# A change to a kernel

A Trainium2 kernel in raw Bass. Each change is traced through the code before it is run; then its result is given, and at the end why.

## The inputs

From the reference program:

~~~python
D_MODEL = 1024
BATCH = 1
SEQ = 1024
DEPTH = 1
DEC_BATCH = 8
DEC_SEQ = 1
PAST_LEN = 2048
PAGE_SIZE = 128
HEAD_DIM = 64
N_HEADS_SB = 8
SB_WIDTH = N_HEADS_SB * HEAD_DIM
SB_BLOCK = 128
SB_BIAS_INIT = -6.0
DIL_CONFIGS = ((128, 1), (512, 4), (2048, 16))
N_DIL_GROUPS = len(DIL_CONFIGS)
HEADS_PER_GROUP = 4
DIL_GROUP_WIDTH = HEADS_PER_GROUP * HEAD_DIM
DIL_WIDTH = N_DIL_GROUPS * DIL_GROUP_WIDTH
IN_SPLITS = (SB_WIDTH,) * 3 + (DIL_WIDTH,) * 3 + (D_MODEL,) * 2
IN_WIDTH = sum(IN_SPLITS)
ROPE_THETA = 10000.0
RMS_EPS = 1e-6
N_EXPERTS = 64
N_EXPERT_GROUPS = 8
TOPK_GROUPS = 4
TOP_K = 8
D_EXPERT = 256
D_SHARED = 256
ROUTED_SCALE = 2.5
MOE_BLOCK_PROMPT = 128
MOE_BLOCK_SAMPLE = 8
kernel_name = 'hybrid_stickbreak_dilated_moe_step'
F32 = jnp.float32
_drawn_inputs = setup_inputs
def setup_inputs(seed: int = 0) -> dict:
    key = jax.random.key(seed)
    ks = iter(jax.random.split(key, 32))
    def nrm(shape, scale=1.0):
        return jax.random.normal(next(ks), shape, jnp.float32) * scale
    def gain(shape):
        return 1.0 + nrm(shape, 0.02)
    n_pages = PAST_LEN // PAGE_SIZE
    n_used = DEC_BATCH * n_pages
    n_pool = n_used + max(1, n_used // 4)
    inp = {}
    inp['x_prompt'] = nrm((BATCH, SEQ, D_MODEL))
    inp['x_sample'] = nrm((DEC_BATCH, DEC_SEQ, D_MODEL))
    inp['cache_sb_kv'] = nrm((DEPTH, n_pool, PAGE_SIZE, 2, N_HEADS_SB, HEAD_DIM))
    inp['page_table'] = jax.random.permutation(next(ks), n_pool)[:n_used].reshape(DEC_BATCH, n_pages).astype(jnp.int32)
    for g, (win, _) in enumerate(DIL_CONFIGS):
        inp['cache_win%d_kv' % g] = nrm((DEPTH, DEC_BATCH, min(win, PAST_LEN), 2, HEADS_PER_GROUP, HEAD_DIM))
    inp['norm1_g'] = gain((DEPTH, D_MODEL))
    inp['w_in'] = nrm((DEPTH, D_MODEL, IN_WIDTH), D_MODEL ** -0.5)
    inp['qn_g'] = gain((DEPTH, HEAD_DIM))
    inp['kn_g'] = gain((DEPTH, HEAD_DIM))
    inp['sb_bias'] = SB_BIAS_INIT + nrm((DEPTH, N_HEADS_SB), 0.1)
    inp['w_br_a'] = nrm((DEPTH, SB_WIDTH, D_MODEL), SB_WIDTH ** -0.5)
    inp['w_br_b'] = nrm((DEPTH, DIL_GROUP_WIDTH, D_MODEL), DIL_GROUP_WIDTH ** -0.5)
    inp['w_out'] = nrm((DEPTH, D_MODEL, D_MODEL), D_MODEL ** -0.5)
    inp['norm2_g'] = gain((DEPTH, D_MODEL))
    inp['w_router'] = nrm((DEPTH, D_MODEL, N_EXPERTS), D_MODEL ** -0.5)
    inp['router_bias'] = nrm((DEPTH, N_EXPERTS), 0.01)
    inp['w_e_gate'] = nrm((DEPTH, N_EXPERTS, D_MODEL, D_EXPERT), D_MODEL ** -0.5)
    inp['w_e_up'] = nrm((DEPTH, N_EXPERTS, D_MODEL, D_EXPERT), D_MODEL ** -0.5)
    inp['w_e_down'] = nrm((DEPTH, N_EXPERTS, D_EXPERT, D_MODEL), D_EXPERT ** -0.5)
    inp['w_s_gate'] = nrm((DEPTH, D_MODEL, D_SHARED), D_MODEL ** -0.5)
    inp['w_s_up'] = nrm((DEPTH, D_MODEL, D_SHARED), D_MODEL ** -0.5)
    inp['w_s_down'] = nrm((DEPTH, D_SHARED, D_MODEL), D_SHARED ** -0.5)
    return inp
def setup_inputs(seed=0):
    import zlib
    import numpy as np
    out = dict(_drawn_inputs(seed))
    spreads = {}
    factors = {'qn_g': 3.554, 'kn_g': 3.178}
    for name, (base, spread) in spreads.items():
        noise = np.random.default_rng([zlib.crc32(name.encode()), seed]).standard_normal(out[name].shape)
        drawn = base * np.exp(spread * noise) if base else spread * noise
        out[name] = __import__('jax').numpy.asarray(drawn.astype(out[name].dtype))
    for name, factor in factors.items():
        out[name] = (out[name] * factor).astype(out[name].dtype)
    return out
~~~

## The kernel

This version passes the check below. Parts that the changes do not touch are left out, as marked.

~~~python
import math
from contextlib import ExitStack
import numpy as np
import concourse.bass as bass
from concourse import mybir
ALU = mybir.AluOpType
ACT = mybir.ActivationFunctionType
F32 = mybir.dt.float32
F32R = mybir.dt.float32r
I32 = mybir.dt.int32
AX_X = mybir.AxisListType.X
P = 128
D = 1024
S = 1024
NS = 8
T = S + NS
NT = S // P + 1
# ... lines 18 to 20 left out
HD = 64
SBH = 8
SBW = SBH * HD
WIN = (128, 512, 2048)
DIL = (1, 4, 16)
NG = 3
GH = 4
GW = GH * HD
# ... lines 29 to 46 left out
def plan_projection():
    items = []
    for n in ORDER:
        width = 512 if n < 7 else 256
        for t in range(NT):
            items.append(dict(n=n, t=t, w=width, normed=3 <= n <= 5,
                              turned=n in (0, 1, 3, 4, 5) and t < NT - 1))
    return items
TURN_BASE = {0: 0, 1: 4, 3: 8, 4: 12, 5: 16}
def build(nc, a, o):
# ... lines 57 to 61 left out
    scratch = dict(
        ht=dram("ht_scratch", [P, KC * T]),
        samp=dram("samp_scratch", [NS, 3 * SBW + 3 * DW]),
        dv=dram("dv_scratch", [S, DW]),
# ... lines 66 to 75 left out
    with ExitStack() as ctx:
        sb = lambda name, shape, dt=F32: ctx.enter_context(nc.sbuf_tensor(name, shape, dt))
# ... lines 78 to 86 left out
        with ExitStack() as attention:
            turned = attention.enter_context(nc.sbuf_tensor("turned", [P, 20, S], F32))
            phase_project(nc, a, o, scratch, ident, turned)
# ... lines 90 to 92 left out
            phase_prompt_window(nc, a, o, scratch, ident, turned, odT)
            phase_stick(nc, a, o, scratch, ident, turned, oT)
            nc.clear_and_free_semaphores(held)
            nc.all_engine_barrier()
            phase_gate(nc, a, o, scratch, turned, oT, odT)
            phase_out(nc, a, o, scratch, ident, turned, scores)
            phase_route(nc, a, o, scratch, ident, turned, scores, expert_row, slot_info)
        phase_experts(nc, a, o, scratch, ident, expert_row, slot_info)
        phase_finish(nc, a, o, scratch)
def phase_project(nc, a, o, sc, ident, turned):
    (y_prompt, y_sample, sb_prompt, sb_sample, win0_p, win0_s, win1_p, win1_s, win2_p, win2_s) = o
    win_p, win_s = (win0_p, win1_p, win2_p), (win0_s, win1_s, win2_s)
    items = plan_projection()
    NI = len(items)
# ... lines 107 to 110 left out
    GP = 4
    NPC = NPAGES // GP
# ... lines 113 to 117 left out
    with ExitStack() as ctx:
        sb = lambda name, shape, dt=F32: ctx.enter_context(nc.sbuf_tensor(name, shape, dt))
        sem = sc["semaphore"]
        xin = turned[:, 8:10, :]
        h = turned[:, 10:12, :]
        raw = turned[:, 12:14, :]
        gain = turned[:, 14, :]
        junk = turned[:, 15, :]
        kbuf = turned[:, 8:12, :].rearrange("p (n b) (j d) -> p n (b j) d", n=NKB, d=SBW)
        prod = turned[:, 12:14, :].rearrange("p b (j d) -> p (b j) d", d=SBW)
        q = turned[:, 14, :].rearrange("p (n d) -> p n d", n=2)
        s_z = turned[:, 15, :].rearrange("p (s a h) -> p s a h", s=NS, h=SBH)
# ... lines 130 to 137 left out
        wraw = turned[:, 16:, :].rearrange("p a (b n) -> p (a b) n", n=512)
# ... lines 139 to 184 left out
        n_normed = [sum(x["normed"] for x in items[:i]) for i in range(NI + 1)]
        n_turned = [sum(x["turned"] for x in items[:i]) for i in range(NI + 1)]
# ... lines 187 to 196 left out
        def stores(i):
# ... lines 198 to 202 left out
            if n in (1, 2):
                dst = (sb_prompt[0, 0, r0:r0 + P, n - 1] if t < NT - 1 else sb_sample[0, :, 0, n - 1])
                out.append((dst.rearrange("s h d -> s (h d)"), 0, SBW))
            if n >= 3:
                for half in range(items[i]["w"] // GW):
                    part, g = divmod(2 * (n - 3) + half, NG)
                    if part == 0:
                        continue
                    if t == NT - 1:
                        out.append((win_s[g][0, :, WIN[g] - 1, part - 1].rearrange("s h d -> s (h d)"), half * GW, GW))
                        continue
                    if part == 2:
                        out.append((sc["dv"][r0:r0 + P, g * GW:(g + 1) * GW], half * GW, GW))
                    w0 = r0 - (S - min(WIN[g], S))
                    if w0 >= 0:
                        out.append((win_p[g][0, 0, w0:w0 + P, part - 1].rearrange("s h d -> s (h d)"), half * GW, GW))
            return out
        plan = [stores(i) for i in range(NI)]
        store_value = [16 * sum(len(plan[j]) for j in range(i % NSTAGE, i + 1, NSTAGE)) for i in range(NI)]
        with nc.Block() as block:
            @block.sync
            def _(sp):
# ... lines 225 to 228 left out
                def load_keys(n):
# ... lines 230 to 232 left out
                    if c == 0:
                        sp.dma_start(q[:, s % 2, :], sc["samp"][s:s + 1, 0:SBW].broadcast_to([P, SBW])).then_inc(q_in[s % 2], 16)
                    for j in range(GP):
                        pg = sp.value_load(pages[0:1, n * GP + j:n * GP + j + 1], min_val=0, max_val=n_pool - 1)
# ... lines 237 to 255 left out
                for i in range(NI):
# ... lines 257 to 272 left out
                    if i == C0 + NCH + 1:
                        sp.wait_ge(s_score_ready, NCH)
                        sp.dma_start(sc["sz"], turned[:, 15, :]).then_inc(sz_out, 16)
# ... lines 276 to 280 left out
            def _(pool):
                pool.memset(eps[:, :], EPS).then_inc(eps_set, 1)
                def low_w(u):
                    pool.wait_ge(w_hi_ready, u + 1)
                    pool.tensor_tensor(w_lo(u), w_raw(u), w_hi(u).bitcast(F32), ALU.subtract).then_inc(w_lo_ready, 1)
# ... lines 286 to 301 left out
            def _(act):
# ... lines 303 to 307 left out
                def split_w(u):
# ... lines 309 to 315 left out
                    act.activation(w_hi(u), w_raw(u), ACT.Copy).then_inc(w_hi_ready, 1)
# ... lines 317 to 322 left out
                def take_hT(t):
# ... lines 324 to 328 left out
                    act.activation(rawT(t), pH[:, :].rearrange("p (c t) -> p c t", t=P)[:, :, :m], ACT.Copy).then_inc(raw_ready, 1)
                    act.wait_ge(raw_ready, t + 1)
                    act.activation(hT_hi[:, :, t * P:t * P + m], rawT(t), ACT.Copy).then_inc(hi_ready, 1)
# ... lines 332 to 342 left out
                for i in range(NI + 3):
# ... lines 344 to 355 left out
                    if i < NI:
# ... lines 357 to 366 left out
                        act.activation(stage[:m, i % NSTAGE, :w], pP[:m, i % 4, :w], ACT.Copy, scale=scale).then_inc(stage_ready, 1)
# ... lines 368 to 373 left out
                    if j >= 0 and items[j]["turned"]:
# ... lines 375 to 380 left out
                        act.activation(turned[:, TURN_BASE[n]:TURN_BASE[n] + 4, t * P:(t + 1) * P],
                                       pT[:, n_turned[j] % 2, :].rearrange("p (c t) -> p c t", t=P),
                                       ACT.Copy).then_inc(turn_copied, 1)
            @block.vector
            def _(dve):
# ... lines 386 to 398 left out
                def take_low(t):
                    m = rows_of(t)
                    dve.wait_ge(hi_ready, t + 1)
                    dve.tensor_tensor(hT_lo[:, :, t * P:t * P + m], rawT(t),
                                      hT_hi[:, :, t * P:t * P + m].bitcast(F32), ALU.subtract).then_inc(lo_ready, 1)
                def norm(i):
# ... lines 405 to 426 left out
                    dve.tensor_tensor(x4[:, :, 0, :], A[:, :, 0, :], B[:, :, 0, :], ALU.subtract)
                    dve.tensor_tensor(x4[:, :, 1, :], A[:, :, 1, :], B[:, :, 1, :], ALU.add).then_inc(normed, 1)
                def score_keys(n):
# ... lines 430 to 432 left out
                    dve.wait_ge(k_in[n % NKB], 16 * GP * (n // NKB + 1))
                    if n:
                        dve.wait_ge(s_score_ready, n)
                    dve.tensor_tensor(prod, kbuf[:, n % NKB], q[:, s % 2, :].unsqueeze(1).broadcast_to([P, GP, SBW]),
                                      ALU.mult).then_inc(s_prod_ready, 1)
                    dve.wait_ge(s_prod_ready, n + 1)
                    dve.tensor_reduce(s_z[:, s, c * GP:(c + 1) * GP, :].rearrange("p a h -> p (a h)"),
# ... lines 440 to 458 left out
            def _(pe):
# ... lines 460 to 467 left out
                    last.then_inc(hT_psum, 1)
                pe.wait_ge(ident_in, 16)
                turn_h(0)
                turn_h(1)
                for i in range(NI + 2):
                    if i < NI:
                        t, w = items[i]["t"], items[i]["w"]
                        m = rows_of(t)
                        if i < NT:
                            pe.wait_ge(lo_ready, i + 1)
                        if i >= 4:
                            pe.wait_ge(stage_ready, i - 3)
                        for c in range(KC):
                            u = i // NT * KC + c
                            if t == 0:
                                pe.wait_ge(w_lo_ready, u + 1)
                            hi, lo = hT_hi[:, c, t * P:t * P + m], hT_lo[:, c, t * P:t * P + m]
                            pe.matmul(pP[:m, i % 4, :w], hi, w_hi(u), start=(c == 0), stop=False)
                            pe.matmul(pP[:m, i % 4, :w], hi, w_lo(u), start=False, stop=False)
                            last = pe.matmul(pP[:m, i % 4, :w], lo, w_hi(u), start=False, stop=(c == KC - 1))
                            if c == KC - 1:
                                last.then_inc(p_ready, 1)
                            elif t == NT - 1:
                                last.then_inc(w_used, 1)
                    if i + 2 < NT:
                        turn_h(i + 2)
                    j = i - 2
                    if j >= 0 and items[j]["turned"]:
                        if items[j]["normed"]:
                            pe.wait_ge(normed, n_normed[j + 1])
                        else:
                            pe.wait_ge(stage_ready, j + 1)
                        if n_turned[j] >= 2:
                            pe.wait_ge(turn_copied, n_turned[j] - 1)
                        for c in range(4):
                            last = pe.transpose(pT[:, n_turned[j] % 2, c * P:(c + 1) * P],
                                                stage[:, j % NSTAGE, c * P:(c + 1) * P], ident[:, :])
                        last.then_inc(turn_psum, 1)
def phase_stick(nc, a, o, sc, ident, turned, oT):
    QC = 512
    R = 2
    RZ = 3
    items = []
    for hp in range(SBH // 2):
        for c in range(S // QC):
            top = (c + 1) * QC // P - 1
            for kb in range(top, -1, -1):
                off = max(0, kb * P - c * QC)
                items.append(dict(hp=hp, c=c, kb=kb, off=off, first=kb == top, last=kb == 0, diag=kb * P >= c * QC,
# ... lines 517 to 525 stand in the diff
    FOLD, GATHER = VALUES[-1] + 1, VALUES[-1] + 2
    HH = SBH // 2
    HW = HH * HD
    TICKS = max(NI + 5, (NS - 1) * L + GATHER + 1)
    def at(i, step):
        s, rest = divmod(i - step, L)
        return s if rest == 0 and 0 <= s < NS else None
    pool_kv = a["cache_sb_kv"][0].rearrange("n p a h d -> n p a (h d)")
    n_pool = pool_kv.shape[0]
# ... lines 535 to 541 stand in the diff
        before = sb("before", [P, P])
        low = sb("low", [P, R, 2, QC])
# ... lines 544 to 551 stand in the diff
        s_soft = sb("s_soft", [P, 2, NPAGES + 2, SBH])
        s_span = sb("s_span", [P, 2, NPAGES + NPAGES // 2, SBH])
        s_after = sb("s_after", [P, NPAGES, SBH])
        s_logit = sb("s_logit", [P, NPAGES, SBH])
# ... lines 556 to 562 stand in the diff
        s_sums = pS[:, :NPAGES * SBH]
        s_out = pS[:, NPAGES * SBH:NPAGES * SBH + HW]
        s_cols = pS[:, NPAGES * SBH + HW:NPAGES * SBH + HW + NS * SBH // 2].rearrange("p (n s) -> p n s", s=NS)
        consts_in = sem("p_consts_in")
        v_in = sem("p_v_in")
        z_ready = sem("p_z_ready")
        low_ready = sem("p_low_ready")
        exp_ready = sem("p_exp_ready")
# ... lines 571 to 576 stand in the diff
        prob_masked = sem("p_prob_masked")
        pv_done = sem("p_pv_done")
        out_copied = sem("p_out_copied")
        pages_in = sem("s_pages2_in")
        z_in = sem("s_z_in")
        vs_in = [sem(f"s_v_in{i}") for i in range(NVB)]
        s_z_ready = sem("s_z_ready")
        s_low_ready = sem("s_low_ready")
        s_exp_ready = sem("s_exp_ready")
        s_ln_ready = sem("s_ln_ready")
        s_soft_ready = sem("s_soft_ready")
        s_zeros_set = sem("s_zeros_set")
        s_span_ready = sem("s_span_ready")
        s_after_ready = sem("s_after_ready")
        s_sums_ready = sem("s_sums_ready")
        s_logit_ready = sem("s_logit_ready")
        s_prob_ready = sem("s_prob_ready")
        s_v_used = sem("s_v_used")
        s_out_copied = sem("s_out_copied")
        s_mask_ready = sem("s_mask_ready")
        s_folded = sem("s_folded")
        s_gathered = sem("s_gathered")
        with nc.Block() as block:
            @block.sync
            def _(sp):
                sp.dma_start(pages[:, :], a["page_table"].rearrange("s (n a) -> a (s n)", a=1)).then_inc(pages_in, 16)
                sp.dma_start(bias[:, :], a["sb_bias"].broadcast_to([P, SBH])).then_inc(consts_in, 16)
                sp.dma_start(ntri[:, :], a["ntri"]).then_inc(consts_in, 16)
                sp.dma_start(nones[:, :], a["nones"]).then_inc(consts_in, 16)
                sp.dma_start(before[:, :], a["before"]).then_inc(consts_in, 16)
                sp.dma_start(v[:, :, :], o[2][0, 0, :, 1].rearrange("(t p) h d -> p t (h d)", p=P)).then_inc(v_in, 16)
                sp.dma_start(s_z[:, :, :, :].rearrange("p s a h -> p (s a h)"), sc["sz"]).then_inc(z_in, 16)
                sp.wait_ge(pages_in, 16)
                for m in range(NS * NPC):
                    if m >= NVB:
                        sp.wait_ge(s_v_used, m - NVB + 1)
                    for j in range(GP):
                        pg = sp.value_load(pages[0:1, m * GP + j:m * GP + j + 1], min_val=0, max_val=n_pool - 1)
                        sp.dma_start(vbuf[:, m % NVB, j, :], pool_kv[bass.ds(pg, 1), :, 1, :].rearrange("n p d -> (n p) d")).then_inc(vs_in[m % NVB], 16)
            @block.vector
            def _(dve):
                dve.wait_ge(consts_in, 64)
                dve.tensor_tensor(own_head[:, :], ident[:, 0:HH], ident[:, 32:32 + HH], ALU.add).then_inc(s_mask_ready, 1)
                for b in (2, 3):
                    dve.wait_ge(s_mask_ready, b - 1)
                    dve.tensor_tensor(own_head[:, :], own_head[:, :], ident[:, 32 * b:32 * b + HH], ALU.add).then_inc(s_mask_ready, 1)
                dve.wait_ge(s_mask_ready, 3)
                for i in range(-1, TICKS):
                    j = i - 1
                    if 0 <= j < NI:
# ... lines 627 to 633 stand in the diff
                                                            low[:, j % R, par, off:], ALU.add, ALU.max)
                        last.then_inc(soft_ready, 1)
                    j = i - 3
                    if 0 <= j < NI and items[j]["last"]:
                        it = items[j]
                        dve.wait_ge(pv_done, j + 1)
                        dve.tensor_copy(oT[:, it["hp"], it["c"] * QC:(it["c"] + 1) * QC], pO[:, :]).then_inc(out_copied, 1)
                    j = i + 1
                    if j < NI:
                        off, h = items[j]["off"], 2 * items[j]["hp"]
                        dve.wait_ge(z_ready, j + 1)
                        if j >= R:
                            dve.wait_ge(soft_ready, j - R + 1)
                        for par in range(2):
# ... lines 648 to 653 stand in the diff
                        if s == 0:
                            dve.wait_ge(z_in, 16)
                        dve.tensor_tensor(z, z, bias[:, :].unsqueeze(1).broadcast_to([P, NPAGES, SBH]), ALU.add).then_inc(s_z_ready, 1)
                        dve.wait_ge(s_z_ready, s + 1)
                        if s:
                            dve.wait_ge(s_soft_ready, s)
                        dve.tensor_scalar(s_low[:, :, :], z, 30.0, None, ALU.min).then_inc(s_low_ready, 1)
                    s = at(i, SOFT)
                    if s is not None:
                        dve.wait_ge(s_ln_ready, s + 1)
                        if s >= 2:
                            dve.wait_ge(s_sums_ready, s - 1)
                            dve.wait_ge(s_after_ready, s - 1)
                        dve.tensor_tensor(s_soft[:, s % 2, :NPAGES, :], s_low[:, :, :], s_z[:, s, :, :], ALU.max).then_inc(s_soft_ready, 1)
                    s = at(i, LOGIT)
                    if s is not None:
                        dve.wait_ge(s_sums_ready, s + 1)
                        if s:
                            dve.wait_ge(s_prob_ready, s)
                        dve.tensor_tensor(s_logit[:, :, :], s_sums.rearrange("p (a h) -> p a h", h=SBH), s_z[:, s, :, :],
                                          ALU.add).then_inc(s_logit_ready, 1)
                    s = at(i, FOLD)
                    if s is not None:
                        dve.wait_ge(s_v_used, NPC * (s + 1))
                        if s >= 2:
                            dve.wait_ge(s_gathered, s - 1)
                        dve.tensor_tensor(s_part[:, s % 2, :].rearrange("p (h d) -> p h d", d=HD), s_out.rearrange("p (h d) -> p h d", d=HD),
                                          own_head[:, :].unsqueeze(2).broadcast_to([P, HH, HD]), ALU.mult).then_inc(s_folded, 1)
                dve.wait_ge(s_gathered, NS)
                dve.tensor_copy(oT[:, :, S:T], s_cols).then_inc(s_out_copied, 1)
            @block.gpsimd
            def _(pool):
                pool.memset(s_soft[:, :, NPAGES:, :], 0.0)
                pool.memset(s_span[:, :, NPAGES:, :], 0.0).then_inc(s_zeros_set, 1)
                pool.memset(s_prob[:, :, :, :, :], 0.0).then_inc(s_zeros_set, 1)
                pool.memset(in_half[:, :], 0.0).then_inc(s_zeros_set, 1)
                pool.wait_ge(s_zeros_set, 3)
                for b in range(2):
                    pool.memset(in_half[64 * b:64 * b + 64, b:b + 1], 1.0).then_inc(s_zeros_set, 1)
                pool.wait_ge(consts_in, 64)
                for i in range(TICKS):
                    if i < NI:
                        it = items[i]
                        off, prev = it["off"], it["prev"]
                        pool.wait_ge(soft_ready, i + 1)
                        if it["diag"]:
                            d = soft[:, i % R, :, off:off + P]
                            pool.tensor_tensor(d, d, before[:, :].unsqueeze(1).broadcast_to([P, 2, P]), ALU.mult).then_inc(soft_masked, 1)
# ... lines 702 to 709 stand in the diff
                        if prev < QC:
                            pool.wait_ge(later_ready, i)
                            last = pool.tensor_tensor(dst[:, :, prev:], old[:, :, prev:], s_[:, :, prev:], ALU.add)
                        last.then_inc(later_ready, 1)
                    j = i - 1
                    if 0 <= j < NI and items[j]["diag"]:
                        pool.wait_ge(prob_ready, j + 1)
                        d = prob[:, j % R, :, items[j]["off"]:items[j]["off"] + P]
                        pool.tensor_tensor(d, d, before[:, :].unsqueeze(1).broadcast_to([P, 2, P]), ALU.mult).then_inc(prob_masked, 1)
                    s = at(i + 1, SOFT)
                    if s is not None:
                        pool.wait_ge(s_soft_ready, s + 1)
                        page_sp = s_soft[:, s % 2]
                        pool.tensor_tensor(s_span[:, 0, :NPAGES, :], page_sp[:, 1:NPAGES + 1, :], page_sp[:, 2:NPAGES + 2, :], ALU.add).then_inc(s_span_ready, 1)
                        pool.wait_ge(s_span_ready, 3 * s + 1)
                        pool.tensor_tensor(s_span[:, 1, :NPAGES, :], s_span[:, 0, :NPAGES, :], s_span[:, 0, 2:NPAGES + 2, :], ALU.add).then_inc(s_span_ready, 1)
                        pool.wait_ge(s_span_ready, 3 * s + 2)
                        pool.tensor_tensor(s_span[:, 0, :NPAGES, :], s_span[:, 1, :NPAGES, :], s_span[:, 1, 4:NPAGES + 4, :], ALU.add).then_inc(s_span_ready, 1)
                        pool.wait_ge(s_span_ready, 3 * s + 3)
                        if s:
                            pool.wait_ge(s_sums_ready, s)
                            pool.wait_ge(s_after_ready, s)
                        pool.tensor_tensor(s_after[:, :, :], s_span[:, 0, :NPAGES, :], s_span[:, 0, 8:NPAGES + 8, :], ALU.add).then_inc(s_after_ready, 1)
            @block.scalar
# ... lines 734 to 739 stand in the diff
                    if 0 <= j < NI:
                        off, h = items[j]["off"], 2 * items[j]["hp"]
                        act.wait_ge(sums_ready, j + 1)
                        if j >= R:
                            act.wait_ge(pv_done, j - R + 1)
                        for par in range(2):
                            last = act.activation(prob[:, j % R, par, off:], pZ[:, j % RZ, par, off:], ACT.Exp, bias=bias[:, h + par:h + par + 1])
                        last.then_inc(prob_ready, 1)
                    if 0 <= i < NI:
# ... lines 749 to 754 stand in the diff
                        if s >= 2:
                            act.wait_ge(s_v_used, NPC * (s - 1))
                        act.activation(s_prob[:, s % 2, :, :, :HH], s_logit[:, :, :].rearrange("p a (b h) -> p a b h", h=HH), ACT.Exp).then_inc(s_prob_ready, 1)
                    s = at(i, LN)
                    if s is not None:
                        act.wait_ge(s_low_ready, s + 1)
                        act.activation(s_low[:, :, :], s_low[:, :, :], ACT.Exp).then_inc(s_exp_ready, 1)
                    if 0 <= i < NI:
                        off = items[i]["off"]
                        act.wait_ge(exp_ready, i + 1)
                        act.activation(low[:, i % R, :, off:], low[:, i % R, :, off:], ACT.Ln, bias=1.0).then_inc(ln_ready, 1)
                    if s is not None:
                        act.wait_ge(s_exp_ready, s + 1)
                        act.activation(s_low[:, :, :], s_low[:, :, :], ACT.Ln, bias=1.0).then_inc(s_ln_ready, 1)
# ... lines 769 to 774 stand in the diff
                    j = i - 3
                    if 0 <= j < NI:
                        it = items[j]
                        off = it["off"]
                        pe.wait_ge(prob_ready, j + 1)
                        if it["diag"]:
                            pe.wait_ge(prob_masked, n_diag[j + 1])
                        n = it["hp"] * (S // QC) + it["c"]
                        if it["first"] and n:
                            pe.wait_ge(out_copied, n)
                        for par in range(2):
                            last = pe.matmul(pO[64 * par:64 * par + 64, off:], v[:, it["kb"], (2 * it["hp"] + par) * HD:(2 * it["hp"] + par + 1) * HD],
                                             prob[:, j % R, par, off:], start=it["first"], stop=it["last"], skip_group_check=True)
                        last.then_inc(pv_done, 1)
                    j = i + 1
                    if j < NI:
                        it = items[j]
                        if j >= RZ:
                            pe.wait_ge(prob_ready, j - RZ + 1)
                        for par in range(2):
                            b = 64 * par
                            last = pe.matmul(pZ[:, j % RZ, par, it["off"]:], turned[b:b + 64, 4 + it["hp"], it["kb"] * P:(it["kb"] + 1) * P],
                                             turned[b:b + 64, it["hp"], it["c"] * QC + it["off"]:(it["c"] + 1) * QC],
                                             start=True, stop=True, skip_group_check=True)
                        last.then_inc(z_ready, 1)
                    j = i - 1
# ... lines 801 to 816 stand in the diff
                        pe.wait_ge(s_folded, s + 1)
                        for hp in range(SBH // 2):
                            last = pe.matmul(s_cols[:, hp, s:s + 1], s_part[:, s % 2, (hp % 2) * P:(hp % 2 + 1) * P], in_half[:, hp // 2:hp // 2 + 1],
                                             start=True, stop=True, skip_group_check=True)
                        last.then_inc(s_gathered, 1)
                    for c in range(NPC):
                        s = at(i, VALUES[c])
                        if s is not None:
                            m = s * NPC + c
                            if c == 0:
                                pe.wait_ge(s_prob_ready, s + 1)
                            pe.wait_ge(vs_in[m % NVB], 16 * GP * (m // NVB + 1))
                            for j in range(GP):
                                for b in range(2):
                                    tile = 2 * b + j % 2
                                    last = pe.matmul(s_out[32 * tile:32 * tile + 32, :],
                                                     s_prob[:, s % 2, c * GP + j, b, :],
                                                     vbuf[:, m % NVB, j, b * HW:(b + 1) * HW],
                                                     start=(c == 0 and j < 2), stop=(c == NPC - 1 and j >= 2), skip_group_check=True)
                            last.then_inc(s_v_used, 1)
                    s = at(i, SUMS)
                    if s is not None:
                        pe.wait_ge(s_soft_ready, s + 1)
                        if s:
                            pe.wait_ge(s_logit_ready, s)
                        pe.wait_ge(s_after_ready, s + 1)
                        pe.matmul(s_sums, ntri[:, :], s_soft[:, s % 2, :NPAGES, :].rearrange("p a h -> p (a h)"), start=True, stop=False)
                        last = pe.matmul(s_sums, nones[:, :], s_after[:, :, :].rearrange("p a h -> p (a h)"), start=False, stop=True)
                        last.then_inc(s_sums_ready, 1)
def phase_sample_window(nc, a, o, sc, ident):
    NR = NS * NG * GH
    caches = (a["cache_win0_kv"], a["cache_win1_kv"], a["cache_win2_kv"])
    Q0, K0, V0 = 3 * SBW, 3 * SBW + DW, 3 * SBW + 2 * DW
    with ExitStack() as ctx:
        sb = lambda name, shape, dt=F32: ctx.enter_context(nc.sbuf_tensor(name, shape, dt))
        sem = sc["semaphore"]
        kv = sb("kv_win", [P, NS, NG, 2 * GW])
        q = sb("q_win", [P, NS, DW])
        new = sb("new_rows", [NS, 3 * DW])
        prod = sb("prod_win", [P, 2, GW])
        prodn = sb("prod_new", [NS, DW])
        z = sb("z_win", [P, NR])
        znew = sb("z_new", [NS, NG * GH])
        zt = sb("z_turned", [NR, P + 1])
        mde = sb("mde", [NR, 3])
        nmax = sb("nmax", [NR, 1])
        mden = sb("mden", [NS, NG * GH, 3])
        em = sb("em", [P, NS, NG * GH, NS])
        vnew = sb("v_new_part", [NS, NG, GW])
# ... lines 866 to 890 left out
        with nc.Block() as block:
            @block.sync
            def _(sp):
# ... lines 894 to 909 left out
                for g in range(NG):
                    sp.dma_start(sc["od"][g, S:T, :], packed[:, g, :]).then_inc(packed_out, 16)
# ... lines 912 to 977 left out
def phase_prompt_window(nc, a, o, sc, ident, turned, odT):
    STEP = [min(d, S // P) for d in DIL]
    items = []
    for g in range(NG):
        for r in range(STEP[g]):
            for b in range(S // STEP[g] // P):
                items.append(dict(g=g, r=r, b=b, nk=2 if b else 1))
    NI = len(items)
# ... lines 986 to 994 left out
    with ExitStack() as ctx:
        sb = lambda name, shape, dt=F32: ctx.enter_context(nc.sbuf_tensor(name, shape, dt))
        sem = sc["semaphore"]
# ... lines 998 to 1009 left out
        part = sb("part", [P, NG, GW])
# ... lines 1011 to 1032 left out
        v_value = [16 * sum(items[j]["nk"] for j in range(i % 3, i + 1, 3)) for i in range(NI)]
        out_value = [16 * (i // PR + 1) for i in range(NI)]
        with nc.Block() as block:
            @block.sync
            def _(sp):
                sp.dma_start(band[:, :], a["band"]).then_inc(consts_in, 16)
                sp.dma_start(pairs[:, :], a["pairs"]).then_inc(consts_in, 16)
                for i in range(NI + 3):
# ... lines 1041 to 1049 left out
                    if j >= 0:
                        it = items[j]
                        sp.wait_ge(packed_ready, j + 1)
                        sp.dma_start(token_rows(sc["od"][it["g"], :S, :], it, it["b"]), packed[:, j % PR, :]).then_inc(packed_out[j % PR], 16)
# ... lines 1054 to 1061 left out
            def _(pe):
                for i in range(-1, NI + 2):
                    if i + 1 < NI:
# ... lines 1065 to 1068 left out
                        for h in range(GH):
                            b = 64 * (h % 2)
                            qt = tokens(turned[b:b + 64, 8 + 2 * g + h // 2, :], it, it["b"], 1)
                            kt = tokens(turned[b:b + 64, 14 + 2 * g + h // 2, :], it, it["b"] - nk + 1, nk)
# ... lines 1073 to 1105 left out
            def _(act):
                for i in range(NI + 1):
# ... lines 1108 to 1117 left out
                    if j >= 0:
# ... lines 1119 to 1122 left out
                        act.activation(eT[:, j % 2, :GH * nk * P], pT[:, :GH * nk * P], ACT.Copy).then_inc(eT_ready, 1)
                for t in range(NT + 1):
# ... lines 1125 to 1128 left out
                    if t >= 1:
# ... lines 1130 to 1132 left out
                        act.activation(odT[:, :, u * P:u * P + m], pO[:, u % 2, :2 * P].rearrange("p (c t) -> p c t", c=2)[:, :, :m],
                                       ACT.Copy).then_inc(odT_ready, 1)
            @block.vector
            def _(dve):
# ... lines 1137 to 1165 left out
                for t in range(NT):
# ... lines 1167 to 1171 left out
                    dve.tensor_tensor(wg[:m, :, :], cb[:, :, GW:GW + GH], top[:m, :].unsqueeze(1).broadcast_to([m, NG, GH]), ALU.subtract).then_inc(wg_sub, 1)
# ... lines 1173 to 1178 left out
                    for g in range(NG):
                        last = dve.tensor_tensor(part[:m, g, :].rearrange("p (h d) -> p h d", d=HD), cb[:, g, :GW].rearrange("p (h d) -> p h d", d=HD),
# ... lines 1181 to 1184 left out
                    chain(dve.tensor_tensor(part[:m, 0, :], part[:m, 0, :], part[:m, 1, :], ALU.add))
                    dve.tensor_tensor(mixed[:m, t % 2, :], part[:m, 0, :], part[:m, 2, :], ALU.add).then_inc(mixed_ready, 1)
def phase_gate(nc, a, o, sc, turned, oT, odT):
    caches, win_s = (a["cache_win0_kv"], a["cache_win1_kv"], a["cache_win2_kv"]), (o[5], o[7], o[9])
    NC = T // 3
    G0 = 3 * SBW + 3 * DW
    flat = turned[:, :, :].rearrange("p a b -> p (a b)")
    mixT = flat[:, KC * T:2 * KC * T].rearrange("p (c t) -> p c t", c=KC)
    w_view = a["w_in"][0].rearrange("(p c) n -> p c n", c=KC)
    NI = KC * 3
# ... lines 1195 to 1197 left out
    with ExitStack() as ctx:
        sb = lambda name, shape, dt=F32: ctx.enter_context(nc.sbuf_tensor(name, shape, dt))
        sem = sc["semaphore"]
# ... lines 1201 to 1206 left out
        A1, B1 = SBW // P * D, SBW // P * D + GW // P * D
# ... lines 1208 to 1225 left out
        with nc.Block() as block:
# ... lines 1227 to 1250 left out
            def _(pe):
                for i in range(NI):
# ... lines 1253 to 1272 left out
                    for k, (w, x, nk) in enumerate(((wa, oT, SBW // P), (wb, odT, GW // P))):
# ... lines 1274 to 1278 left out
            def _(act):
                def split(m):
# ... lines 1281 to 1283 left out
                    act.activation(w_hi[:, m % RW], w_raw[:, m % RW], ACT.Copy).then_inc(w_hi_ready, 1)
                def split_h(piece):
                    n, c0, c1 = PIECES[piece]
                    act.wait_ge(h_in[piece], 16)
                    act.activation(hT_hi[:, c0:c1, n * NC:(n + 1) * NC], h_raw[:, n, c0:c1, :], ACT.Copy).then_inc(h_hi_ready, 1)
# ... lines 1289 to 1314 left out
            def _(dve):
                def low(m):
                    dve.wait_ge(w_hi_ready, m + 1)
                    dve.tensor_tensor(w_lo[:, m % RW], w_raw[:, m % RW], w_hi[:, m % RW].bitcast(F32), ALU.subtract).then_inc(w_lo_ready, 1)
                def low_h(piece):
                    n, c0, c1 = PIECES[piece]
                    dve.wait_ge(h_hi_ready, piece + 1)
                    dve.tensor_tensor(hT_lo[:, c0:c1, n * NC:(n + 1) * NC], h_raw[:, n, c0:c1, :],
                                      hT_hi[:, c0:c1, n * NC:(n + 1) * NC].bitcast(F32), ALU.subtract).then_inc(h_lo_ready, 1)
# ... lines 1324 to 1346 left out
def phase_out(nc, a, o, sc, ident, turned, scores):
    flat = turned[:, :, :].rearrange("p a b -> p (a b)")
    h2T = flat[:, :KC * T].rearrange("p (c t) -> p c t", c=KC)
    mixT = flat[:, KC * T:2 * KC * T].rearrange("p (c t) -> p c t", c=KC)
    with ExitStack() as ctx:
        sb = lambda name, shape, dt=F32: ctx.enter_context(nc.sbuf_tensor(name, shape, dt))
        sem = sc["semaphore"]
# ... lines 1354 to 1383 left out
        with nc.Block() as block:
# ... lines 1385 to 1444 left out
            def _(act):
                act.wait_ge(set_up, 3)
                for t in range(NT + 1):
# ... lines 1448 to 1453 left out
                    if t >= 1:
# ... lines 1455 to 1457 left out
                        act.activation(h2T[:, :, u * P:u * P + m], pT[:, :].rearrange("p (c t) -> p c t", t=P)[:, :, :m], ACT.Copy).then_inc(h2T_ready, 1)
# ... lines 1459 to 1483 left out
def phase_route(nc, a, o, sc, ident, turned, scores, expert_row, slot_info):
# ... lines 1485 to 1488 left out
    h2T = turned[:, :, :].rearrange("p a b -> p (a b)")[:, :KC * T].rearrange("p (c t) -> p c t", c=KC)
    with ExitStack() as ctx:
        sb = lambda name, shape, dt=F32: ctx.enter_context(nc.sbuf_tensor(name, shape, dt))
        sem = sc["semaphore"]
        rbias = sb("rbias", [P, E])
        before = sb("before_r", [P, P])
        ones = sb("ones_r", [P, P])
        earlier = sb("earlier", [P, EG, EG])
# ... lines 1497 to 1544 left out
        x12 = turned[:, :, :].rearrange("p a b -> p (a b)")[:, KC * T:KC * T + 4 * D].rearrange("p (n r d) -> p n r d", n=2, d=D)
# ... lines 1546 to 1574 left out
        with nc.Block() as block:
# ... lines 1576 to 1625 left out
            def _(act):
                for i in range(NGU):
# ... lines 1628 to 1634 left out
                    act.activation(up[:, i % 2, :], pG[:, i % 2, 1, :NC], ACT.Copy).then_inc(silu_ready, 1)
# ... lines 1636 to 1677 left out
            def _(dve):
# ... lines 1679 to 1720 left out
                chain(dve.scalar_tensor_tensor(wsum[:, :], wsum[:, :], 1.0, valid[:, :], ALU.add, ALU.subtract))
# ... lines 1722 to 1743 left out
                chain(dve.tensor_tensor(begin[:, :], end[:, :], nblk[:, :], ALU.subtract))
# ... lines 1745 to 1784 left out
def phase_experts(nc, a, o, sc, ident, expert_row, slot_info):
# ... lines 1786 to 1795 left out
    with ExitStack() as ctx:
        sb = lambda name, shape, dt=F32: ctx.enter_context(nc.sbuf_tensor(name, shape, dt))
        sem = sc["semaphore"]
# ... lines 1799 to 1835 left out
        with nc.Block() as block:
# ... lines 1837 to 1894 left out
            def _(pe):
# ... lines 1896 to 1942 left out
                def body(it, which):
                    for j in range(U):
                        gate_up(it, j, which != "last" or j < U - 1)
                        if which != "first" or j > 0:
# ... lines 1947 to 1949 left out
                body(0, "first")
# ... lines 1951 to 1956 left out
            def _(act):
                def w_high(it, j):
# ... lines 1959 to 1962 left out
                    act.activation(whi[:, r, :], w[:, r, 2, :], ACT.Copy).then_inc(whi_ready, 1)
# ... lines 1964 to 1967 left out
                def hid_high(it, j):
# ... lines 1969 to 1972 left out
                    act.activation(hhi[:, r, :, :], hid[:, r, :, :P], ACT.Copy).then_inc(hhi_ready, 1)
                def put(it, j):
# ... lines 1975 to 1978 left out
                    act.activation(y[:, :], pY[:, :], ACT.Copy, scale=scale[:, j % 2, 2:3]).then_inc(y_copied, 1)
                    act.activation(y_tail[:, :], pQ[:, :QW], ACT.Copy, scale=scale[:, j % 2, 3:4]).then_inc(y_copied, 1)
                def body(it, which):
                    for j in range(U):
# ... lines 1983 to 1985 left out
                        if which != "first" or j > 0:
                            put(it, j - 1)
                body(0, "first")
# ... lines 1989 to 1993 left out
            def _(dve):
# ... lines 1995 to 2004 left out
                def w_low(it, j):
# ... lines 2006 to 2009 left out
                    dve.tensor_tensor(wlo[:, r, :], w[:, r, 2, :], whi[:, r, :].bitcast(F32), ALU.subtract).then_inc(wlo_ready, 1)
                def gate(it, j):
# ... lines 2012 to 2018 left out
                    dve.tensor_tensor(hlo[:, r, :, :], hid[:, r, :, :P], hhi[:, r, :, :].bitcast(F32), ALU.subtract).then_inc(hlo_ready, 1)
# ... lines 2020 to 2031 left out
                body(0, "first")
# ... lines 2033 to 2036 left out
def phase_finish(nc, a, o, sc):
    sem = sc["semaphore"]
    copied = sem("c_copied")
    with nc.Block() as block:
        @block.sync
        def _(sp):
            sp.dma_start(o[0][0].rearrange("(p n) d -> p (n d)", p=P), sc["x2"][:S, :].rearrange("(p n) d -> p (n d)", p=P)).then_inc(copied, 16)
            sp.dma_start(o[1][:, 0], sc["x2"][S:T, :]).then_inc(copied, 16)
# ... lines 2045 to 2048 left out
_OUTS = ([(1, S, D), (NS, 1, D), (1, 1, S, 2, SBH, HD), (1, NS, 1, 2, SBH, HD)]
         + [s for w in WIN for s in ((1, 1, min(w, S), 2, GH, HD), (1, NS, w, 2, GH, HD))])
def shape_constants():
# ... lines 2052 to 2054 left out
    c["ntri"] = -(i >= j).astype(np.float32)
    c["nones"] = -np.ones((P, P), np.float32)
# ... lines 2057 to 2067 left out
    share = DIL[2] // (S // P)
# ... lines 2069 to 2072 left out
    pos[:S] = np.arange(S)
    pos[S:] = PAST
# ... lines 2075 to 2092 left out
~~~

## The check

Each version is built for the chip and then run in the instruction-level simulator with its race detector on. The run must end, and the outputs must be finite and agree with the reference within bounds. A version can fail by a data race, a semaphore race, a deadlock, NaN or inf, wrong values, a read of memory that it has not written, or a refusal by the build. The simulator fills memory that was never written with NaN and refuses most reads of bytes that still belong to an earlier tile.

## Change 1, to the kernel above

~~~diff
--- before.py
+++ after.py
@@ -517,9 +517,10 @@
                                   prev=min(QC, off + P) if kb * P >= c * QC else 0))
     NI = len(items)
     n_diag = [sum(x["diag"] for x in items[:i]) for i in range(NI + 1)]
+    n_kept = [sum(not x["last"] for x in items[:i]) for i in range(NI + 1)]
     GP = 4
     NPC = NPAGES // GP
-    NVB = 4
+    NVB = 3
     L = 5
     LOW, LN, SOFT, SUMS, LOGIT, PROB = 1, 2, 3, 4, 5, 6
     VALUES = [6, 7, 8, 9]
@@ -535,7 +536,7 @@
     with ExitStack() as ctx:
         sb = lambda name, shape, dt=F32: ctx.enter_context(nc.sbuf_tensor(name, shape, dt))
         sem = sc["semaphore"]
-        v = sb("v_rows", [P, S // P, SBW])
+        spare = turned[:, 8:, :].rearrange("p a b -> p (a b)")
         bias = sb("bias", [P, SBH])
         ntri = sb("ntri", [P, P])
         nones = sb("nones", [P, P])
@@ -544,8 +545,15 @@
         soft = sb("soft", [P, R, 2, QC])
         later = sb("later", [P, 2, 2, QC])
         prob = sb("prob", [P, R, 2, QC])
-        spare = turned[:, 8:, :].rearrange("p a b -> p (a b)")
-        vbuf = sb("vbuf", [P, NVB, GP, SBW])
+        soft_hi = sb("soft_hi", [P, R, 2, QC], F32R)
+        soft_lo = sb("soft_lo", [P, R, 2, QC], F32R)
+        later_hi = sb("later_hi", [P, 2, 2, QC], F32R)
+        later_lo = sb("later_lo", [P, 2, 2, QC], F32R)
+        ntri_r = sb("ntri_r", [P, P], F32R)
+        nones_r = sb("nones_r", [P, P], F32R)
+        VW = NVB * GP * SBW
+        vbuf = spare[:, :VW].rearrange("p (n j d) -> p n j d", n=NVB, j=GP)
+        v = spare[:, VW:VW + S // P * SBW].rearrange("p (t d) -> p t d", d=SBW)
         pages = sb("pages2", [1, NS * NPAGES], I32)
         s_z = sb("s_z", [P, NS, NPAGES, SBH])
         s_low = sb("s_low", [P, NPAGES, SBH])
@@ -556,7 +564,7 @@
         s_prob = sb("s_prob", [P, 2, NPAGES, 2, 32])
         own_head = sb("own_head", [P, HH])
         in_half = sb("in_half", [P, 2])
-        s_part = spare[:, :2 * HW].rearrange("p (n d) -> p n d", n=2)
+        s_part = spare[:, VW + S // P * SBW:VW + S // P * SBW + 2 * HW].rearrange("p (n d) -> p n d", n=2)
         pZ = ctx.enter_context(nc.psum_tensor("pZ", [P, RZ, 2, QC], F32))
         pO = ctx.enter_context(nc.psum_tensor("pO", [P, QC], F32))
         pS = ctx.enter_context(nc.psum_tensor("pS", [P, 512], F32))
@@ -571,6 +579,11 @@
         ln_ready = sem("p_ln_ready")
         soft_ready = sem("p_soft_ready")
         soft_masked = sem("p_soft_masked")
+        soft_hi_ready = sem("p_soft_hi_ready")
+        soft_lo_ready = sem("p_soft_lo_ready")
+        later_hi_ready = sem("p_later_hi_ready")
+        later_lo_ready = sem("p_later_lo_ready")
+        signs_ready = sem("p_signs_ready")
         later_ready = sem("p_later_ready")
         sums_ready = sem("p_sums_ready")
         prob_ready = sem("p_prob_ready")
@@ -627,7 +640,6 @@
                         off, h = items[j]["off"], 2 * items[j]["hp"]
                         dve.wait_ge(ln_ready, j + 1)
                         if j >= R:
-                            dve.wait_ge(sums_ready, j - R + 1)
                             dve.wait_ge(later_ready, j - R + 1)
                         for par in range(2):
                             last = dve.scalar_tensor_tensor(soft[:, j % R, par, off:], pZ[:, j % RZ, par, off:], bias[:, h + par:h + par + 1],
@@ -648,6 +660,22 @@
                             last = dve.tensor_scalar(low[:, j % R, par, off:], pZ[:, j % RZ, par, off:], bias[:, h + par:h + par + 1], 30.0,
                                                      ALU.add, ALU.min)
                         last.then_inc(low_ready, 1)
+                    j = i - 1
+                    if 0 <= j < NI:
+                        it = items[j]
+                        off = it["off"]
+                        dve.wait_ge(soft_hi_ready, j + 1)
+                        if j >= R:
+                            dve.wait_ge(sums_ready, j - R + 1)
+                        dve.tensor_tensor(soft_lo[:, j % R, :, off:], soft[:, j % R, :, off:], soft_hi[:, j % R, :, off:].bitcast(F32),
+                                          ALU.subtract).then_inc(soft_lo_ready, 1)
+                        if not it["last"]:
+                            kk = it["kb"] % 2
+                            dve.wait_ge(later_ready, j + 1)
+                            dve.tensor_copy(later_hi[:, kk, :, off:], later[:, kk, :, off:]).then_inc(later_hi_ready, 1)
+                            dve.wait_ge(later_hi_ready, n_kept[j + 1])
+                            dve.tensor_tensor(later_lo[:, kk, :, off:], later[:, kk, :, off:], later_hi[:, kk, :, off:].bitcast(F32),
+                                              ALU.subtract).then_inc(later_lo_ready, 1)
                     s = at(i, LOW)
                     if s is not None:
                         z = s_z[:, s, :, :]
@@ -702,8 +730,8 @@
                             pool.wait_ge(soft_masked, n_diag[i + 1])
                         kk = it["kb"] % 2
                         dst, old, s_ = later[:, kk], later[:, 1 - kk], soft[:, i % R]
-                        if i:
-                            pool.wait_ge(sums_ready, i)
+                        if n_kept[max(0, i - 1)]:
+                            pool.wait_ge(later_lo_ready, n_kept[i - 1])
                         last = None
                         if prev > off:
                             last = pool.tensor_copy(dst[:, :, off:prev], s_[:, :, off:prev])
@@ -734,6 +762,8 @@
             def _(act):
                 act.wait_ge(consts_in, 64)
                 act.preload_act_table_set("natural_log_exp_and_others")
+                act.activation(ntri_r[:, :], ntri[:, :], ACT.Copy).then_inc(signs_ready, 1)
+                act.activation(nones_r[:, :], nones[:, :], ACT.Copy).then_inc(signs_ready, 1)
                 act.wait_ge(s_zeros_set, 3)
                 for i in range(-1, TICKS):
                     j = i - 2
@@ -749,6 +779,15 @@
                         off = items[i]["off"]
                         act.wait_ge(low_ready, i + 1)
                         act.activation(low[:, i % R, :, off:], low[:, i % R, :, off:], ACT.Exp).then_inc(exp_ready, 1)
+                    j = i - 1
+                    if 0 <= j < NI:
+                        off = items[j]["off"]
+                        act.wait_ge(soft_ready, j + 1)
+                        if items[j]["diag"]:
+                            act.wait_ge(soft_masked, n_diag[j + 1])
+                        if j >= R:
+                            act.wait_ge(sums_ready, j - R + 1)
+                        act.activation(soft_hi[:, j % R, :, off:], soft[:, j % R, :, off:], ACT.Copy).then_inc(soft_hi_ready, 1)
                     s = at(i, PROB)
                     if s is not None:
                         act.wait_ge(s_logit_ready, s + 1)
@@ -769,6 +808,7 @@
             @block.tensor
             def _(pe):
                 pe.wait_ge(consts_in, 64)
+                pe.wait_ge(signs_ready, 2)
                 pe.wait_ge(s_zeros_set, 5)
                 pe.wait_ge(v_in, 16)
                 for i in range(-1, TICKS):
@@ -801,16 +841,17 @@
                     if 0 <= j < NI:
                         it = items[j]
                         off, prev = it["off"], it["prev"]
-                        pe.wait_ge(soft_ready, j + 1)
-                        if it["diag"]:
-                            pe.wait_ge(soft_masked, n_diag[j + 1])
+                        if not it["first"] and prev < QC:
+                            pe.wait_ge(soft_ready, j + 1)
+                            pe.wait_ge(later_lo_ready, n_kept[j])
+                            for par in range(2):
+                                for part in (later_hi, later_lo):
+                                    pe.matmul(pZ[:, j % RZ, par, prev:], nones_r[:, :], part[:, 1 - it["kb"] % 2, par, prev:],
+                                              start=False, stop=True, skip_group_check=True)
+                        pe.wait_ge(soft_lo_ready, j + 1)
                         for par in range(2):
-                            last = pe.matmul(pZ[:, j % RZ, par, off:], ntri[:, :], soft[:, j % R, par, off:], start=False, stop=True, skip_group_check=True)
-                        if not it["first"] and prev < QC:
-                            pe.wait_ge(later_ready, j)
-                            for par in range(2):
-                                last = pe.matmul(pZ[:, j % RZ, par, prev:], nones[:, :], later[:, 1 - it["kb"] % 2, par, prev:],
-                                                 start=False, stop=True, skip_group_check=True)
+                            for part in (soft_hi, soft_lo):
+                                last = pe.matmul(pZ[:, j % RZ, par, off:], ntri_r[:, :], part[:, j % R, par, off:], start=False, stop=True, skip_group_check=True)
                         last.then_inc(sums_ready, 1)
                     s = at(i, GATHER)
                     if s is not None:
~~~

### Trace

1. Hunks in order.
- `n_kept` counts items that are not `last`; `NVB` goes 4 to 3.
- `v` and `vbuf` become views of `turned[:, 8:, :]`, and `s_part`, already one, moves behind them.
- New F32R buffers: `soft_hi/lo`, `later_hi/lo`, `ntri_r`, `nones_r`.
- Five new semaphores.
- DVE's `soft` write loses its `sums_ready` wait.
- DVE gains `soft_lo`, `later_hi`, `later_lo`.
- Pool's `sums_ready` wait becomes `later_lo_ready`.
- ACT gains two constant copies and `soft_hi`.
- PE waits `signs_ready` and feeds split operands into `pZ`, with the `later` part first.

2. Space in `spare`. It is 12*1024 = 12288 words. `VW` = 3*4*512 = 6144, so `vbuf` is 0..6143. `v` is 8*512 = 4096 words, 6144..10239. `s_part` is 2*256 words, 10240..10751. They are disjoint and inside. Scores read `turned[b:b+64, it["hp"]]` and `4 + it["hp"]`, slots 0..7 only, so nothing live is overlaid in this phase. As separate allocations, 16 KiB and 32 KiB go; 4*8 KiB plus 1 KiB come. SBUF use falls.

3. Can the early DMAs into `spare` meet reads of the window phase (`turned[..., 8 + ...]`, `14 + ...`)? Those are PE reads inside an earlier `nc.Block`. Stack-allocated buffers of that phase are reused by the stick phase's first DMAs in the old code too, which only works if the block end orders engines. The block's exit code is not printed; the DMA's overlay asks nothing beyond that ordering.

4. `NVB` = 3. m=0,1,2 load freely; m=3 waits `s_v_used` 1, slot 0, and PE expects `vs_in[0]` >= 64*2. m=31: slot 1, wait `s_v_used` 29, count 64*11; uses of slot 1 are 1,4,...,31, eleven. Each slot has its own semaphore and refills only after use. Matches.

5. `soft` slot reuse without `sums_ready`. Readers of `soft[j-2]` are now Pool (`later_ready` >= j-1, waited), ACT's `soft_hi(j-2)` and DVE's `soft_lo(j-2)`. PE no longer reads it. DVE waited `soft_hi_ready` >= j-1 when it issued `soft_lo(j-2)`, one tick before `soft(j-1)`. That closes ACT. For DVE's own read: in the next tick `low(j+1)` waits `soft_ready` >= j, set by an instruction behind `soft_lo(j-2)` in DVE's strict FIFO. For the very last item no `low` follows, but item NI-3 has kb=2, so it is kept and DVE waited its `later_hi_ready` behind `soft_lo`. Closed.

6. `soft_hi[j%2]` write on ACT waits `sums_ready` >= j-1, items through j-2. PE's sums of j-2 waited `soft_lo_ready` >= j-1, so DVE's read of the old `soft_hi` is finished as well. `soft_lo` has the same wait on DVE. Reads of the new `soft`: ACT waits `soft_ready` and, on the diagonal, `soft_masked`; DVE comes behind `soft_hi_ready`.

7. `later` reuse on Pool. Item i writes slot kb%2, last written by item i-2, since chunks have 4 or 8 items and parity alternates across their borders (kb 1, 0, then 3 or 7). Readers on other engines are DVE's splits. The wait is `n_kept[i-1]`, kept items 0..i-2. i=0 and 1: count 0, skipped. i=2: 1, item 0. i=4 (first of chunk 1, kb=7): `n_kept[3]` = 3, covers item 2 (kb=1). i=5: `n_kept[4]` = 3; item 3 is `last` and never split. Exact.

8. `later_hi/lo` reuse is the suspicious one. DVE at item j writes slot kb(j)%2. PE at item j-1 reads `1 - it["kb"] % 2`, which is the same slot. With j=2 (kb=1): DVE writes slot 1; PE's item 1 (kb=2) reads slot 1, holding item 0's data. DVE's printed wait is only `sums_ready` >= j-R+1 = 1, which covers item 0, not item 1. Does another wait cover it? DVE also waited `soft_hi_ready` >= 3. ACT issues `soft_hi(2)` in tick 3, after `prob` of j = i-2 = 1, preceded by `act.wait_ge(sums_ready, j + 1)` = 2. So `soft_hi_ready` 3 implies sums of item 1 are complete. In general `soft_hi(j)` sits behind the wait for `sums_ready` >= j in the same ACT tick. Ordered transitively, though not by the nearby wait. At a chunk's first item the preceding `last` item's reading is covered in the same way.

9. PE's reads of `later_hi/lo`. Item j not first waits `n_kept[j]`, including j-1. Columns: diagonal item with off=256 has prev=384, and its predecessor wrote from off=384. Non-diagonal prev=0, predecessor off=0 (kb=4 in chunk 1 has off 0). Everything read was written. DVE reads `later[kk, :, off:]`, which Pool fills with a copy off:prev and an add prev: before `later_ready`.

10. `pZ`. The first accumulate of an item must follow DVE's read of the scores. The non-first path waits `soft_ready` >= j+1; the first-item path waits `soft_lo_ready`, which is behind `soft_hi_ready` behind `soft_ready`. Both keep DVE and PE off one bank. `prob` on ACT still waits `sums_ready`, incremented on the last matmul of the item. Score matmuls into the slot wait for `prob_ready`. Accumulating with start=False after the start=True score matmul on all 128 partitions finds bits set over off:, and prev >= off on diagonals.

11. Deadlock, tick i. DVE: `soft(i-1)` needs ACT `ln(i-1)` of tick i-1 and Pool item i-3. `low(i+1)` needs PE Z(i+1), needing `prob(i-2)`, needing sums(i-2) of PE tick i-1. `soft_lo(i-1)` needs ACT `soft_hi(i-1)` of tick i, which follows `prob(i-2)` and `exp(i)`; the latter needs `low(i)` from DVE tick i-1. `later_hi(i-1)` needs Pool item i-1, whose waits are `soft_ready` i and splits through i-3. Before it Pool had masked `prob(i-3)` and, possibly, `s_after`, needing DVE SOFT of tick i-1. PE sums(i-1) then needs `soft_lo(i-1)`. Sample steps: PE VALUES[0] needs ACT PROB in the same tick, which sits after `soft_hi(i-1)`, not dependent on that PE step. No edge points forwards. Start: ACT sets `signs_ready` before waiting on anything but consts, and PE's Z(0) follows. Last trip: sums(NI-1) at tick NI, prob at NI+1, PV at NI+2; TICKS covers NI+5.

12. Operands. F32R goes with F32R in each matmul; widths are 128..512, one bank. `.bitcast(F32)` on the high half follows the pattern of `hT_lo`. DVE `tensor_copy` to F32R is a new form here; DVE already writes F32R through `tensor_tensor`. The Trainium skill does not say how a copy rounds to float32r. Even an imprecise split leaves a residual that `later_lo` subtracts if the written value is rounded. The constants are 0 and -1, exact. `ACT.Copy` beside Exp and Ln: the "ScalarE: Activation LUTs" page says copy is in every table set, so the preloaded set holds it.

13. Weighing. No fault found. The riskiest access is DVE's overwrite of `later_hi/lo` against PE's previous item, closed by ACT's `act.wait_ge(sums_ready, j + 1)` ahead of `soft_hi`. Remaining doubt lies in the rounding of the F32R copy and the unseen block exit. The forecast is a pass.

Verdict before the run: it passes the check (chance of passing: 86 in 100).

### Result

The version passed the check. It also gave the right result on a Trainium2 chip.

## Why change 1 passed

A near version failed with a data race:

~~~text
PsumBankConflict: PSUM bank conflict (core 0): PE WRITE(pZ) and the earlier DVE READ(pZ) both use PSUM bank 2, partitions 0-31, and nothing orders them: the earlier instruction is DVE instruction #633 and engine PE is only synchronized with DVE instructions through #630.
[cut]
~~~

From that version to this one:

~~~diff
--- before.py
+++ after.py
@@ -843,4 +843,5 @@
                         off, prev = it["off"], it["prev"]
                         if not it["first"] and prev < QC:
+                            pe.wait_ge(soft_ready, j + 1)
                             pe.wait_ge(later_lo_ready, n_kept[j])
                             for par in range(2):
~~~

The new PE order is the fragile place. For a non-first item PE now adds the `later_hi`/`later_lo` product into `pZ[:, j % RZ, par, prev:]` before it waits for `soft_lo_ready`. DVE reads that same `pZ` slot in the `scalar_tensor_tensor` that makes `soft` for item j. The remaining wait, `pe.wait_ge(later_lo_ready, n_kept[j])`, covers only splits through item j-1. DVE issues `later_lo` of item j-1 in tick j and `soft` of item j in tick j+1, so that wait says nothing about the read.

`pe.wait_ge(soft_ready, j + 1)` closes it. `soft_ready` is incremented by the second parity's read, so both banks are free when PE writes.

The near version lacked exactly this line, and the message names PE WRITE(pZ) against DVE READ(pZ). The pair is likely item 1: slot 1, parity 0 is bank 2 if `pZ` starts at bank 0, and PE's wait there is `n_kept[1]` = 1, item 0's split. DVE #630 is then likely that split and #633 the read of item 1.

The deciding rule is on the PSUM skill page: two engines must not access one bank × quadrant at once, and the chip does not arbitrate. The message enforces the same rule. The near version on a chip: not run.

The trace in hindsight. The forecast was right. Step 10 decided it: it named `soft_ready` >= j+1 on the non-first path and `soft_lo_ready` on the first-item path as what keeps DVE and PE off one bank, which is what the near version broke. Step 13 ranked another access as riskiest, the overwrite of `later_hi/lo`; step 8's closure of that through ACT's wait before `prob` recounts correctly. Step 3 rested on the unprinted block exit, and step 12 left the rounding of the DVE copy to F32R open. The pass settles both for this version in the simulator, and the right chip result shows that the copy and the splits are accurate enough there.

To carry over. When an accumulating matmul is moved ahead of another in the same PSUM bank, check that its own wait covers the other engine's last read of that bank for the same item, not only the readiness of its operands from the item before.
